# A change to a kernel

A Trainium2 kernel in Tile. Each change is traced through the code before it is run; then its result is given, and at the end why.

## The inputs

From the reference program:

~~~python
D_MODEL = 1024
BATCH = 1
SEQ = 1024
DEPTH = 1
DEC_BATCH = 8
DEC_SEQ = 1
PAST_LEN = 1024
PAGE_SIZE = 128
RW_HEADS = 8
RW_HEAD_DIM = 64
RW_WIDTH = RW_HEADS * RW_HEAD_DIM
DECAY_LORA = 64
AAA_LORA = 64
GATE_LORA = 128
RW_COLS = 3 * RW_WIDTH + DECAY_LORA + AAA_LORA + GATE_LORA
RW_SPLITS = (RW_WIDTH, 2 * RW_WIDTH, 3 * RW_WIDTH, 3 * RW_WIDTH + DECAY_LORA,
             3 * RW_WIDTH + DECAY_LORA + AAA_LORA)
GN_EPS = 64e-5
SWA_HEADS = 8
SWA_KV_HEADS = 2
SWA_GROUPS = SWA_HEADS // SWA_KV_HEADS
SWA_HEAD_DIM = 64
SWA_Q = SWA_HEADS * SWA_HEAD_DIM
SWA_KV = SWA_KV_HEADS * SWA_HEAD_DIM
WINDOW = 128
BLOCK = 128
ROPE_THETA = 500000.0
ROPE_DIM = SWA_HEAD_DIM // 4
MEM_LEN = 256
MEM_HEADS = 4
MEM_HEAD_DIM = 128
MEM_WIDTH = MEM_HEADS * MEM_HEAD_DIM
N_BRANCH = 3
D_FF = 4 * D_MODEL
NORM_EPS = 1e-5
IN_COLS = RW_COLS + SWA_Q + 2 * SWA_KV + MEM_WIDTH + N_BRANCH * D_MODEL
kernel_name = 'hybrid_rwkv7_swa_sink_memxattn_decode_step'
F32 = jnp.float32
~~~

The reference program's inputs, by name, type and shape:

~~~text
x_prompt: float32 [1, 1024, 1024]
x_sample: float32 [8, 1, 1024]
state_rwkv: float32 [1, 8, 8, 64, 64]
state_rwkv_shift: float32 [1, 8, 1792]
cache_swa_k: float32 [1, 8, 128, 2, 64]
cache_swa_v: float32 [1, 8, 128, 2, 64]
cache_mem_k: float32 [1, 8, 256, 4, 128]
cache_mem_v: float32 [1, 8, 256, 4, 128]
mem_prompt: float32 [1, 256, 1024]
norm_mix: float32 [1, 1024]
w_in: float32 [1, 1024, 6144]
rw_mu: float32 [1, 1792]
rw_w0: float32 [1, 512]
rw_w2: float32 [1, 64, 512]
rw_a0: float32 [1, 512]
rw_a2: float32 [1, 64, 512]
rw_g2: float32 [1, 128, 512]
rw_k_k: float32 [1, 512]
rw_k_a: float32 [1, 512]
rw_r_k: float32 [1, 8, 64]
rw_ln_w: float32 [1, 512]
rw_ln_b: float32 [1, 512]
q_norm: float32 [1, 64]
k_norm: float32 [1, 64]
swa_sinks: float32 [1, 8]
mem_norm: float32 [1, 1024]
w_mem_kv: float32 [1, 1024, 1024]
xq_norm: float32 [1, 128]
xk_norm: float32 [1, 128]
w_br_a: float32 [1, 512, 1024]
w_br_b: float32 [1, 512, 1024]
w_br_c: float32 [1, 512, 1024]
w_out: float32 [1, 1024, 1024]
norm_ffn: float32 [1, 1024]
w_up: float32 [1, 1024, 4096]
w_down: float32 [1, 4096, 1024]
~~~

## The kernel

This version passes the check below. Parts that the changes do not touch are left out, as marked.

~~~python
from contextlib import ExitStack
import numpy as np
import concourse.bass as bass
import concourse.tile as tile
from concourse import mybir
from concourse._compat import with_exitstack
F32 = mybir.dt.float32
F32R = mybir.dt.float32r
I32 = mybir.dt.int32
AF = mybir.ActivationFunctionType
ALU = mybir.AluOpType
AX = mybir.AxisListType
PSUM = bass.MemoryType.PSUM
DRAM = bass.MemoryType.DRAM
P = 128
T = 1024
NS = 8
NT = T + NS
D = 1024
KT = D // P
GR = [(0, 384), (384, 384), (768, 264)]
TT = [(i * P, P) for i in range(8)] + [(T, NS)]
RWC = 1792
NRT = RWC // P
Q0, K0, V0, X0, G0 = 1792, 2304, 2432, 2560, 3072
CH = 64
NC_ = T // CH
NEG = -1.0e30
HALF_E = 0.3032653298563167
MAGIC = float(0x5F3759DF)
HQ = NT // 4
CHAIN = {1: 0, 6: 0, 7: 0, 4: 0, 5: 1, 3: 1, 2: 2}
# ... lines 33 to 57 left out
    rs = np.zeros((P, NT), np.float32)
# ... lines 59 to 69 left out
def segments(c0, n):
    out = []
    for g, (s, w) in enumerate(GR):
        a, b = max(c0, s), min(c0 + n, s + w)
        if a < b:
            out.append((g, a - s, a - c0, b - a))
    return out
@with_exitstack
def tile_step(ctx, tc, I, O):
    nc = tc.nc
    V, A, G, PE, SY = nc.vector, nc.scalar, nc.gpsimd, nc.tensor, nc.sync
    cnt = [0]
    def mk(pool, tag, shape, dt=F32, bufs=1):
        cnt[0] += 1
        return pool.tile(list(shape), dt, name=f"{tag}_{cnt[0]}", tag=tag, bufs=bufs)
    cp = ctx.enter_context(tc.tile_pool(name="cp", bufs=1, reuse_waits="tile"))
    ring = ctx.enter_context(tc.tile_pool(name="ring", bufs=1, reuse_waits="tile"))
    hp_, pm_ = ExitStack(), ExitStack()
    hp = hp_.enter_context(tc.tile_pool(name="h", bufs=1, side="right", reuse_waits="tile"))
    pm = pm_.enter_context(tc.tile_pool(name="pm", bufs=1, space=PSUM))
    dr = ctx.enter_context(tc.tile_pool(name="dr", bufs=1, space=DRAM))
    def mm_bank(shape=(P, 512)):
        return mk(pm, "mm", shape, bufs=3)
    def sm_bank(shape=(P, 512)):
        return mk(pm, "sm", shape, bufs=3)
    def cp_bank(shape=(P, 512)):
        return mk(pm, "cp", shape, bufs=2)
    def copy(eng, out, in_):
        if eng is A:
            A.activation(out, in_, AF.Copy)
        else:
            eng.tensor_copy(out, in_)
    def rsqrt(v, y, t):
        V.tensor_scalar(y.bitcast(I32), v.bitcast(I32), 1, None, op0=ALU.logical_shift_right)
        V.tensor_scalar(y.bitcast(I32), y.bitcast(I32), -1.0, MAGIC, op0=ALU.mult, op1=ALU.add)
        for _ in range(3):
            V.tensor_tensor(t, y, y, ALU.mult)
            V.scalar_tensor_tensor(t, t, -0.5, v, ALU.mult, ALU.mult)
            V.scalar_tensor_tensor(y, t, 1.5, y, ALU.add, ALU.mult)
    def const(name, shape):
        t = mk(cp, name, shape)
        SY.dma_start(t, I[name])
        return t
# ... lines 113 to 119 left out
        at = 0
# ... lines 121 to 133 left out
    def wload(src, a, n):
        st = mk(ring, "wst", [P, a, n], F32, 2)
        SY.dma_start(st, src)
        return st
    def wpiece(src, a, n, pool=None, tag="w", hbufs=2, eng=V, st=None):
        st = wload(src, a, n) if st is None else st
        hi = mk(pool or ring, tag + "h", [P, a, n], F32R, hbufs)
        lo = mk(pool or ring, tag + "l", [P, a, n], F32R, hbufs)
        with ExitStack() as held:
            for op in (hold.pop(0) if hold else ()):
                held.enter_context(tc.issue_after(op.ins))
            A.activation(hi, st, AF.Copy)
            last_lo[:] = [eng.tensor_tensor(lo, st, hi.bitcast(F32), ALU.subtract)]
        return hi, lo
    def dense(out, ws, xs, first=True, last=True):
        n = len(ws)
        for k in range(n):
            (wh, wl), (xh, xl) = ws[k], xs[k]
            PE.matmul(out, lhsT=wh, rhs=xh, start=first and k == 0, stop=False)
            PE.matmul(out, lhsT=wh, rhs=xl, start=False, stop=False)
            end = PE.matmul(out, lhsT=wl, rhs=xh, start=False, stop=last and k == n - 1)
        return end
# ... lines 156 to 159 left out
    sp = start.enter_context(tc.tile_pool(name="start", bufs=1, reuse_waits="tile"))
    def norm_tile(pool, xt, rows, gain, on_act, put, bufs=3, fast=False):
        ss = mk(pool, "nss", [P, 3], F32, 3)
        sq, hn = mk(pool, "hsq", [P, D]), mk(pool, "hn", [P, D], F32, bufs)
# ... lines 164 to 176 left out
    def put_x(c0, n):
        def put(b, q):
            for g, off, boff, w in segments(c0, n):
                o = (slice(None), slice(4 * q, 4 * q + 4), slice(off, off + w))
                last[:] = (A.activation(h[g][0][o], b[:, :, boff:boff + w], AF.Copy),
                           V.tensor_tensor(h[g][1][o], b[:, :, boff:boff + w], h[g][0][o].bitcast(F32), ALU.subtract))
        return put
    xts, raw = [], []
# ... lines 185 to 207 left out
    def col(c):
        return pv[:, c:c + 1]
    hsel = const("c_hsel", [P, 2])
    evs = [None, None]
    def in_proj(c0, evac):
        if not hold and evs[0] is not None:
            hold.append((evs[0],))
        w = pre.pop(c0, None) or wpiece(w_in[:, :, c0:c0 + P], KT, P, eng=G)
        for g, (s, n) in enumerate(GR):
            b = mm_bank([P, n])
            dense(b, [(w[0][:, k], w[1][:, k]) for k in range(KT)], [(h[g][0][:, k], h[g][1][:, k]) for k in range(KT)])
            op = evac(g, s, n, b)
        evs[:] = evs[1], op
# ... lines 221 to 230 left out
    todo = list(range(24))
    def gates(n):
        for _ in range(min(n, len(todo))):
            i = todo.pop(0)
            def evac(g, s, w, b):
                gt = mk(hp, "gt", [P, w], F32, 2)
                op = A.activation(gt, b, AF.Tanh, scale=0.5)
                SY.dma_start(gate_d[i, :, s:s + w], gt)
                return op
            in_proj(G0 + i * P, evac)
# ... lines 241 to 248 left out
    ra = rwa.enter_context(tc.tile_pool(name="rwkva", bufs=1, reuse_waits="tile"))
    rk = rw.enter_context(tc.tile_pool(name="rwkvk", bufs=1, side="right", reuse_waits="tile"))
# ... lines 251 to 265 left out
    wh, wl = mk(ra, "lwh", [P, 2, 512], F32R), mk(ra, "lwl", [P, 512], F32R)
# ... lines 267 to 283 left out
    def rw_proj(mt, out):
        z = mk(ra, "z", [P, NT + 1])
        G.memset(z[:, 0:1], 0.0)
        def evac(g, s, n, b):
            return A.activation(z[:, 1 + s:1 + s + n], b, AF.Copy)
        in_proj(mt * P, evac)
        G.tensor_copy(zl[:, :, mt], z[:, T:T + 9])
        V.tensor_tensor(out[:, 0:T], z[:, 0:T], z[:, 1:T + 1], ALU.subtract)
        V.tensor_tensor(out[:, T:NT], shT[:, :, mt], z[:, T + 1:NT + 1], ALU.subtract)
        V.scalar_tensor_tensor(out, out, col(C_MU + mt), z[:, 1:NT + 1], ALU.mult, ALU.add)
# ... lines 294 to 296 left out
    wx = [mk(ra, f"lx{i}", [P, NT], F32R) for i in range(2)]
# ... lines 298 to 303 left out
    A.activation(sg, sg, AF.Tanh, scale=0.5)
    V.tensor_scalar(sg, sg, 0.5, 0.5, op0=ALU.mult, op1=ALU.add)
    def pair_proj(j):
        for mt in (4 + j, j, 8 + j):
            zs = mk(ra, "zso", [P, NT])
            rw_proj(mt, zs)
            SY.dma_start(zs_d[mt], zs)
    pair_proj(0)
    mem_ = ExitStack()
    sp = mem_.enter_context(tc.tile_pool(name="mem", bufs=1, side="right", reuse_waits="tile"))
    def put_mem(t):
        def put(b, q):
            o = (slice(None), slice(4 * q, 4 * q + 4), slice(t * P, t * P + P))
            A.activation(hm[0][o], b, AF.Copy)
            V.tensor_tensor(hm[1][o], b, hm[0][o].bitcast(F32), ALU.subtract)
        return put
# ... lines 320 to 360 left out
    rp = rw.enter_context(tc.tile_pool(name="rwkvb", bufs=1, side="right", reuse_waits="tile"))
    W, Q4, HN = T // 2, T // 4, NC_ // 2
    WS = W + 2 * NS
    def unit(jj, q):
# ... lines 365 to 452 left out
        def ch(t):
            return t[:, 0:W].rearrange("p (c t) -> p c t", t=CH)
# ... lines 455 to 460 left out
        BR, CK = mk(rp, "BR", [P, HN, 2, CH], F32, 2), mk(ra, "CK", [P, HN, 2, CH])
# ... lines 462 to 466 left out
        GM = mk(rp, "GM", [P, HN, 2, P], F32, 2)
# ... lines 468 to 484 left out
        CKT, UV = mk(rp, "CKT", [P, HN, P], F32, 2), mk(rp, "UV", [P, HN, P], F32, 2)
# ... lines 486 to 495 left out
        XW = mk(rp, "XW", [64, 16, 32])
        V.transpose(XW[32:64], gm[0:32, :, 32:64])
        AT = mk(ra, "AT", [P, NT])[:, :1024].rearrange("p (s t) -> p s t", t=32)
        SY.dma_start(AT, a_d[u].rearrange("m k s t -> (m k) s t").unsqueeze(0).to_broadcast([4, 32, 32, 32]))
        X = mk(rp, "X", [P, 8, 32])
# ... lines 501 to 514 left out
        XP = mk(rp, "Y", [32, 16, 32])
# ... lines 516 to 528 left out
        Y = mk(rp, "Y", [P, 4, P])
# ... lines 530 to 532 left out
        for cc in range(4):
            ST = [states[2 * jj + e] for e in range(2)]
# ... lines 535 to 569 left out
        st = mk(rp, "gst", [P, 8, 6])
# ... lines 571 to 596 left out
        st = SY.dma_start(oa_d[pr, :, t0:t0 + Q4].rearrange("j p n -> p j n"), bv[:, 0:W].rearrange("p (j n) -> p j n", j=2))
# ... lines 598 to 600 left out
    def flush(gen):
        for _ in gen:
            pass
    units = [unit(jj, q) for jj in range(2) for q in range(4)]
    FILL = [lambda: pair_proj(2), lambda: pair_proj(3)] + [lambda i=i: gates((2, 2, 2, 2, 2)[i]) for i in range(5)]
# ... lines 606 to 620 left out
    xa = ms_.enter_context(tc.tile_pool(name="xatta", bufs=1, reuse_waits="tile"))
# ... lines 622 to 626 left out
        def evac(g, s, n, b):
            A.activation(xsq[:, s:s + n], b, AF.Square)
            return A.activation(xg[:, s:s + n], b, AF.Copy, scale=col(C_XN))
# ... lines 630 to 656 left out
    xm = smp_.enter_context(tc.tile_pool(name="xsmp", bufs=1, side="right", reuse_waits="tile"))
    xp = ms_.enter_context(tc.tile_pool(name="xattb", bufs=1, side="right", reuse_waits="tile"))
    def xunit(hd, u, xh, xl, sn):
# ... lines 660 to 688 left out
        SY.dma_start(oc_d[hd, :, u * 256:u * 256 + 256], oc)
    def skewed(units, lag=(0, 1, 2)):
        live, now = [], 0
        def advance():
            for q in list(live):
                if now - q[1] in lag and next(q[0], "end") == "end":
                    live.remove(q)
        for g in units:
            live.append((g, now))
            advance()
            now += 1
        while live:
            advance()
            now += 1
# ... lines 703 to 717 left out
    def rwkv_sample():
# ... lines 719 to 726 left out
        def bk(i):
            return vec[:, i].unsqueeze(1).to_broadcast([P, 8, 64])
# ... lines 729 to 749 left out
        Y = mk(xm, "kc", [NS, 512], F32, 5)
        SY.dma_start(Y, ys_d)
        st = mk(xm, "gst", [NS, 8, 6])
        ag = mk(xm, "gag", [NS, 8, 2])
        for i in range(8):
            V.bn_stats(st[:, i], Y[:, i * 64:i * 64 + 64])
            V.bn_aggr(ag[:, i], st[:, i])
        vv = mk(xm, "gvv", [NS, 3, 8])
        V.tensor_scalar(vv[:, 0], ag[:, :, 1], 64e-5, None, op0=ALU.add)
# ... lines 759 to 771 left out
    def xunits():
        for hd in range(4):
            for u in range(4):
                yield xunit(hd, u, *heads[hd])
                side_step(smp, 1)
            gates((1, 1, 1, 1)[hd])
    def xsample():
# ... lines 779 to 789 left out
        sT = mk(xm, "sT", [P, 2, NS, 4])
        late = None
        for i in range(NS):
            qb = mk(xm, "qb", [P, 4, P], F32, 2)
            SY.dma_start(qb, xs_d[i].rearrange("(h d) -> h d", d=P).partition_broadcast(P))
            for mt in range(2):
                yield
                if late:
                    V.tensor_reduce(late[0], late[1], AX.X, ALU.add)
                kc = mk(xm, "kc", [P, 4, P], F32, 5)
                SY.dma_start(kc, I["cache_mem_k"][0, i, mt * P:(mt + 1) * P])
                G.tensor_tensor(kc, kc, qb, ALU.mult)
                late = (sT[:, mt, i], kc)
        yield
        V.tensor_reduce(late[0], late[1], AX.X, ALU.add)
        yield
        b = sm_bank([32, 2, P])
# ... lines 807 to 812 left out
        A.activation(es, b, AF.Exp, bias=sv[:, 4:5], scale=sv[:, 1:2], accum_out=sv[:, 5:6])
# ... lines 814 to 822 left out
        for i in range(NS):
            for mt in range(2):
# ... lines 825 to 831 left out
                if mt == 0:
                    V.tensor_copy(ocs[:, :, i], b)
                else:
                    V.tensor_tensor(ocs[:, :, i], ocs[:, :, i], b, ALU.add)
        SY.dma_start(oc_d[:, :, T:NT].rearrange("h p n -> p h n"), ocs)
    def both():
        r, x = rwkv_sample(), xsample()
        for _ in r:
            next(x, None)
            yield
            next(x, None)
            yield
        for _ in x:
            yield
    smp = both()
    pins = [None, None]
    def side_step(gen, n=1):
        with tc.issue_after(pins[0].ins), tc.issue_after(pins[1].ins):
            for _ in range(n):
                next(gen, None)
    skewed(xunits(), (0, 1, 2))
    ms_.close()
    ob_d = mk(dr, "ob", [4, P, NT])
    sw, swe = ExitStack(), ExitStack()
    ba = swe.enter_context(tc.tile_pool(name="swaa", bufs=1, reuse_waits="tile"))
    bp = sw.enter_context(tc.tile_pool(name="swab", bufs=1, side="right", reuse_waits="tile"))
    kf, ksq = mk(ba, "qf", [P, NT], F32, 2), mk(ba, "qsq", [P, NT])
    rc, rsn = mk(ba, "rc", [P, NT]), mk(ba, "rs", [P, NT])
    SY.dma_start(rc, I["c_rc"])
    SY.dma_start(rsn, I["c_rs"])
# ... lines 862 to 871 left out
    def rope(t):
        for hh in (0, 64):
            SY.dma_start(rot[hh:hh + 8], t[hh + 8:hh + 16])
            SY.dma_start(rot[hh + 8:hh + 16], t[hh:hh + 8])
        V.tensor_tensor(rot, rot, rsn, ALU.mult)
        V.tensor_tensor(t, t, rc, ALU.mult)
        V.tensor_tensor(t, t, rot, ALU.add)
    def head_norm(sq, ntile, post):
        sb = sm_bank([P, 9, 2])
        for i, (c0, n) in enumerate(TT[:ntile]):
            PE.matmul(sb[:n, i], lhsT=sq[:, c0:c0 + n], rhs=hsel, start=True, stop=True)
        sn = mk(bp, "sn", [P, 3, 9, 2], F32, 2)
# ... lines 884 to 891 left out
    def evac_k(g, s, n, b):
        A.activation(ksq[:, s:s + n], b, AF.Square)
        return A.activation(kf[:, s:s + n], b, AF.Copy, scale=col(C_KN))
    in_proj(K0, evac_k)
    sn = head_norm(ksq, 9, 1.0)
    for q in range(3):
        tl = TT[4 * q:4 * q + 4]
        c0, n = tl[0][0], sum(w for _, w in tl)
        b = sm_bank([P, 512])
        for i, (s, w) in enumerate(tl):
            for hh in range(2):
                PE.matmul(b[hh * 64:hh * 64 + 64, s - c0:s - c0 + w],
# ... lines 904 to 906 left out
    KH, KL = mk(bp, "KH", [P, 2, T], F32R), mk(bp, "KL", [P, 2, T], F32R)
# ... lines 908 to 916 left out
    def evac_v(g, s, n, b):
        return A.activation(vf[:, s:s + n], b, AF.Copy)
    in_proj(V0, evac_v)
    G.tensor_copy(vn, vf[:, T:NT])
    VB = mk(bp, "VB", [P, 8, 2, 2, 64], F32R)
# ... lines 922 to 940 left out
    V.tensor_copy(stail, b)
    for i, nm in enumerate(("cache_swa_k", "cache_swa_v")):
        G.dma_start(O[10 + i][0, :, P - 1].rearrange("b a d -> b (a d)"), stail[:, i])
    qs, qss = mk(bp, "qs", [P, NS, 4]), mk(bp, "qss", [P, NS, 4])
    def qtile(j):
        kv = j // 2
        qf, qsq = mk(ba, "qf", [P, NT], F32, 2), mk(ba, "qsq", [P, NT])
        def evac(g, s, n, b):
            A.activation(qsq[:, s:s + n], b, AF.Square)
            return A.activation(qf[:, s:s + n], b, AF.Copy, scale=col(C_QN))
# ... lines 951 to 953 left out
        QH = mk(bp, "QH", [P, 2, T], F32R, 2)
# ... lines 955 to 965 left out
    def qunit(j, n, QH, sn, nsn, ob):
# ... lines 967 to 969 left out
        for a in range(2):
            qc = slice(n * P, n * P + P)
            PE.matmul(b[:, a], lhsT=QH[:, a, qc], rhs=KH[:, kv, k0:k0 + 256], start=True, stop=False)
            PE.matmul(b[:, a], lhsT=QH[:, a, qc], rhs=KL[:, kv, k0:k0 + 256], start=False, stop=False)
            pins[0] = PE.matmul(b[:, a], lhsT=identr, rhs=maskr[:, min(n, 1)], start=False, stop=True)
        mx = mk(bp, "mx", [P, 5, 2], F32, 6)
        pins[1] = V.tensor_reduce(mx[:, 0], b, AX.X, ALU.max)
# ... lines 977 to 988 left out
        yield
        nk = 2 if n else 1
        b = sm_bank([P, 2, 2, P])
        for t in range(nk):
# ... lines 993 to 1008 left out
    def qunits():
        tiles = [qtile(0)]
        for j in range(4):
            if j < 3:
                tiles.append(qtile(j + 1))
            else:
                flush(smp)
                swe.close()
                ep.append(early.enter_context(tc.tile_pool(name="branch", bufs=1, reuse_waits="tile")))
                outs.append(split_out(ep[0], oc_d))
            for n in range(8):
                yield qunit(j, n, *tiles[j])
# ... lines 1021 to 1025 left out
    def ssample():
# ... lines 1027 to 1041 left out
        yield
        prod = mk(xm, "prod", [P, NS, 4])
        V.tensor_tensor(prod, qs, kn.unsqueeze(2).to_broadcast([P, NS, 4]), ALU.mult)
        sT = mk(xm, "sT2", [P, 64])
        for kv in range(2):
# ... lines 1047 to 1053 left out
        for kv in range(2):
            hr = slice(kv * 64, kv * 64 + 64)
            b = sm_bank([64, 2])
            for x, t in enumerate((prod, qss)):
                PE.matmul(b[kv * 32:kv * 32 + 32, x:x + 1], lhsT=t[hr].rearrange("p b g -> p (b g)"), rhs=ones[hr],
                          start=True, stop=True)
# ... lines 1060 to 1066 left out
        PE.transpose(b, sT, ident)
        s = mk(xm, "ss", [64, 130])
        V.tensor_scalar(s[:, 0:128], b, rw_[:, 3:4], None, op0=ALU.mult)
        V.tensor_tensor(s[:, 128:129], rw_[:, 0:1], rw_[:, 3:4], ALU.mult)
# ... lines 1071 to 1074 left out
        A.activation(s, s, AF.Exp, bias=rw_[:, 5:6], accum_out=rw_[:, 6:7])
        vt = []
        for q in range(2):
            vc = mk(xm, "kc", [P, 4, P], F32, 5)
            SY.dma_start(vc, vpast[:, 4 * q:4 * q + 4])
            vt.append(vc)
        yield
        V.reciprocal(rw_[:, 7:8], rw_[:, 6:7])
# ... lines 1083 to 1108 left out
        SY.dma_start(ob_d[:, :, T:NT].rearrange("j p n -> p j n"), obs)
    early = ExitStack()
    outs, ep = [], []
    def split_out(pool, d, x=""):
        oh, ol = [mk(pool, f"o{c}{x}", [P, 4, NT], F32R) for c in "hl"]
        for j in range(4):
            st = mk(ring, "wst", [P, NT], F32, 2)
            SY.dma_start(st, d[j])
            with tc.issue_after(pins[1].ins):
                A.activation(oh[:, j], st, AF.Copy)
                V.tensor_tensor(ol[:, j], st, oh[:, j].bitcast(F32), ALU.subtract)
        return oh, ol
    smp3 = ssample()
    skewed(qunits(), (0, 1, 2))
    flush(smp3)
    sw.close()
    smp_.close()
    br_ = ExitStack()
    mp = br_.enter_context(tc.tile_pool(name="merge", bufs=1, reuse_waits="tile"))
    tot = [mk(mp, f"tot{m}", [P, NT]) for m in range(KT)]
    gates(24)
    hp_.close()
    mg_ = ExitStack()
    mg = mg_.enter_context(tc.tile_pool(name="merged", bufs=1, side="right", reuse_waits="tile"))
    mh, ml = [mk(mg, f"m{c}", [P, KT, NT], F32R) for c in "hl"]
    for i, (d, nm, gi) in enumerate(((oc_d, "w_br_c", 16), (oa_d, "w_br_a", 0), (ob_d, "w_br_b", 8))):
        if i == 0:
            outs.append(split_out(mp, oa_d, 1))
        oh, ol = outs[i]
        wbr = I[nm][0].rearrange("(k p) n -> p k n", p=P)
        for m in range(KT):
            if i == 1 and m == 4:
                outs.append(split_out(ep[0], ob_d))
            if m % 2 == 0:
                w = wpiece(wbr[:, :, m * P:(m + 2) * P], 4, 2 * P)
            c = slice(m % 2 * P, m % 2 * P + P)
            gt = mk(mp, "gl", [P, NT], F32, 2) if i else tot[m]
            SY.dma_start(gt, gate_d[gi + m])
            for g, (s, n) in enumerate(GR):
                b = mm_bank([P, n])
                dense(b, [(w[0][:, k, c], w[1][:, k, c]) for k in range(4)],
# ... lines 1150 to 1153 left out
                if i == 2:
                    A.activation(mh[:, m, s:s + n], tot[m][:, s:s + n], AF.Copy, scale=0.5)
                    V.scalar_tensor_tensor(ml[:, m, s:s + n], tot[m][:, s:s + n], 0.5, mh[:, m, s:s + n].bitcast(F32),
                                           ALU.mult, ALU.subtract)
    br_.close()
    early.close()
    pm_.close()
    def sbuf(name, side=None):
        st = ctx.enter_context(ExitStack())
        return st, st.enter_context(tc.tile_pool(name=name, bufs=1, side=side, reuse_waits="tile"))
    pz = ctx.enter_context(tc.tile_pool(name="pz", bufs=1, space=PSUM))
    cb = [sbuf("cb0")[1], None]
    pp = sbuf("pp")[1]
    def bank(c):
        return mk(pz, f"z{c}", [P, 2, 512], bufs=1 if c else 2)
    def low(lo, x, hi):
        V.tensor_tensor(lo, x, hi.bitcast(F32), ALU.subtract)
    def parts(t):
        return t.rearrange("p (l s n) -> p l s n", l=2, s=2)
    right = {}
    def factor(key, s, i, x):
        hi, lo = mk(cb[s], f"h{i}", [P, HQ], F32R, 4), mk(cb[s], f"l{i}", [P, HQ], F32R, 4)
        A.activation(hi, x, AF.Copy)
        low(lo, x, hi)
        right[key, s, i] = hi, lo
    def sums(b11, b12, b21, b22, t1, t2, eng):
        eng.tensor_tensor(t1, b12, b11, ALU.subtract)
        eng.tensor_tensor(t2, b22, t1, ALU.subtract)
        eng.tensor_tensor(b12, b22, b12, ALU.subtract)
        return {1: b11, 5: t1, 6: t2, 2: b21, 3: b22, 7: b12, 4: b21}
    def put_all(f, put, eng):
        for i in (1, 5, 6, 2, 3, 7, 4):
            if i == 4:
                eng.tensor_tensor(f[4], f[2], f[6], ALU.subtract)
            put(i, f[i])
    x1_d = mk(dr, "x1", [KT, P, NT])
    wout = I["w_out"][0].rearrange("(k p) n -> p k n", p=P)
    wo1_, wo1 = sbuf("wo1")
    wo0_, wo0 = sbuf("wo0")
    tt = mk(wo1, "t", [P, 2, HQ])
    rb = mk(wo1, "rb", [P, 2, HQ])
    xs = [[mk(w, f"x{m}", [P, 2, HQ]) for m in range(KT)] for w in (wo0, wo1)]
    accs = [mk(w, "acc", [P, 2, HQ]) for w in (wo0, wo1)]
    def out_pass(p):
        x, acc = xs[p], accs[p]
        for m in range(KT):
            w = wpiece(wout[:, :, m * P:(m + 1) * P], KT, P)
            SY.dma_start(x[m], parts(xT_d[m])[:, :, p])
            yield last_lo[0]
            z = bank(0)
            for l in range(2):
                c = (2 * l + p) * HQ
                dense(z[:, l, :HQ], [(w[0][:, k], w[1][:, k]) for k in range(KT)],
                      [(mh[:, k, c:c + HQ], ml[:, k, c:c + HQ]) for k in range(KT)])
            V.tensor_tensor(x[m], z[:, :, :HQ], x[m], ALU.add)
            SY.dma_start(parts(x1_d[m])[:, :, p], x[m])
            if m == 0:
                A.activation(acc, x[m], AF.Square)
            else:
                sq = mk(wo0, "sq", [P, 2, HQ], F32, 1)
                A.activation(sq, x[m], AF.Square)
                V.tensor_tensor(acc, acc, sq, ALU.add)
    def second_norm(p):
        x, acc = xs[p], accs[p]
        N3 = HQ // 3
        z = bank(2)
        for i in range(6):
            PE.matmul(z[:N3, 0, i:i + 1], lhsT=acc[:, i // 3, i % 3 * N3:i % 3 * N3 + N3], rhs=ones, start=True, stop=True)
        sn = mk(wo1, "sn", [N3, 3, 6], F32, 2)
        V.tensor_scalar(sn[:, 0], z[:N3, 0, :6], 1.0 / D, 1e-5, op0=ALU.mult, op1=ALU.add)
        rsqrt(sn[:, 0], sn[:, 1], sn[:, 2])
        yield
        z = bank(2)
        for i in range(6):
            PE.matmul(z[:, i // 3, i % 3 * N3:i % 3 * N3 + N3], lhsT=sn[:, 1, i:i + 1].to_broadcast([N3, P]),
                      rhs=ident[:N3, :N3], start=True, stop=True)
        A.activation(rb, z[:, :, :HQ], AF.Copy)
        yield
        def norm(m):
            V.scalar_tensor_tensor(x[m], x[m], col(C_FN + m), rb, ALU.mult, ALU.mult)
        def blocks(k):
            return [x[m][:, l] for m in (k, k + 4) for l in range(2)]
        if p == 0:
            for k in range(4):
                norm(k)
                norm(k + 4)
                f = sums(*blocks(k), tt[:, 0], tt[:, 1], G)
                put_all(f, lambda i, v: factor(k, p, i, v), G)
                yield
        else:
            for k in range(4):
                norm(k)
                factor(k, p, 1, x[k][:, 0])
            f = []
            for k in range(4):
                norm(k + 4)
                t = ubt()
                f.append(sums(*blocks(k), t[:, 0], t[:, 1], G))
            for i in (5, 6, 3, 7, 2, 4):
                for k in range(4):
                    if i == 4:
                        G.tensor_tensor(f[k][4], f[k][2], f[k][6], ALU.subtract)
                    factor(k, p, i, f[k][i])
    for _ in out_pass(0):
        pass
    norm = second_norm(0)
    for m, op in enumerate(out_pass(1)):
        if m > 1:
            with tc.issue_after(op.ins):
                next(norm, None)
    for _ in norm:
        pass
    wo0_.close()
    mg_.close()
    u_d = mk(dr, "u", [32, P, NT])
    wup = I["w_up"][0].rearrange("(k p) n -> p k n", p=P)
    wdn = I["w_down"][0].rearrange("(k p) n -> p k n", p=P)
    cb[1] = sbuf("cb1", "right")[1]
    ub = [sbuf("ub", "right")[1]]
    pb_, pb = sbuf("pb", "right")
    up_, up = sbuf("up", "right")
    cnt_u, feeds = [0], {}
    def ubt(shape=(P, 2, HQ)):
        cnt_u[0] += 1
        return mk(ub[cnt_u[0] % len(ub)], "ub", shape, F32, 4)
    def stream(units, load, block, keys, done, slots, lead=None, after=None):
        seq = []
        for u in range(units + 1):
            for i in (1, 5, 4, 6, 2, 3, 7) if u or not lead else (1, 5, 6, 3, 7, 2):
                if i == 4 and u > 0:
                    seq.append((u - 1, 4))
                elif i != 4 and u < units:
                    seq.append((u, i))
        free = list(slots)
        raw, ws, left, zt = {0: load(0)}, {}, {}, {}
        if not lead:
            raw[1] = load(1)
        at = [0]
        def add(u, i, x, y, op):
            s = ws[u, i] = mk(pp, "sw", [P, len(keys(u)), P], F32, 3)
            k = 0
            for q in raw[u]:
                v, w = [block(q, *z) if type(z) is tuple else None for z in (x, y)]
                n = (v if v is not None else w).shape[1]
                v, w = [z[:, k:k + n] if b is None else b for z, b in ((x, v), (y, w))]
                G.tensor_tensor(s[:, k:k + n], v, w, op)
                k += n
        def segs(t, u, x):
            if type(x) is not tuple:
                return [(t, x)]
            out, k = [], 0
            for b in raw[u]:
                v = block(b, *x)
                out.append((t[:, k:k + v.shape[1]], v))
                k += v.shape[1]
            return out
        def fill():
            while at[0] < len(seq) and seq[at[0]][0] in raw and free:
                u, i = seq[at[0]]
                at[0] += 1
                if i == 5:
                    add(u, 5, (1, 0), (1, 1), ALU.add)
                    add(u, 6, ws[u, 5], (0, 0), ALU.subtract)
                    add(u, 3, (0, 1), ws[u, 6], ALU.subtract)
                elif i == 7:
                    add(u, 7, (0, 0), (1, 0), ALU.subtract)
                x = {1: (0, 0), 2: (0, 1), 4: (1, 1)}.get(i)
                x = ws[u, i] if x is None else x
                sl = free.pop(0)
                t = mk(sl[0], sl[1], [P, 2, len(keys(u)), P], F32R, sl[2])
                for (hi, v), (lo, _) in zip(segs(t[:, 0], u, x), segs(t[:, 1], u, x)):
                    A.activation(hi, v, AF.Copy)
                    low(lo, v, hi)
                left[u, i] = t, sl
                if i == 4 and u + 2 < units:
                    raw[u + 2] = load(u + 2)
        def prod(u, i, ss):
            c = CHAIN[i]
            if (u, c) not in zt:
                zt[u, c] = bank(c)
            z, t = zt[u, c], left[u, i][0]
            go = i in (1, 5, 2)
            ks = keys(u)
            nk = len(ks)
            for k in range(nk):
                for q, (a, b) in enumerate(((0, 0), (0, 1), (1, 0))):
                    for s in ss:
                        op = PE.matmul(z[:, s, :HQ], lhsT=t[:, a, k], rhs=right[ks[k], s, i][b], start=go and k + q == 0,
                                  stop=q == 2 and k == nk - 1, skip_group_check=not go)
            done(u, i, z[:, ss[0]:ss[-1] + 1, :HQ], slice(ss[0], ss[-1] + 1))
            return op
        def release(u, i):
            free.append(left[u, i][1])
            fill()
        fill()
        n = 0
        if lead:
            for n, (u, i) in enumerate(seq[:6]):
                with tc.issue_after(prod(u, i, (0,)).ins):
                    lead(n)
            raw[1] = load(1)
            for u, i in seq[:6]:
                prod(u, i, (1,))
                release(u, i)
            n = 6
        while n < len(seq):
            u, i = seq[n]
            prod(u, i, (0, 1))
            release(u, i)
            if after:
                after(u, i)
            n += 1
    cv, us = {}, {}
    wsx, tf = [], []
    def load_up(u):
        t = [mk(*((wsx[1], "wsx") if u % 2 else (ring, "wst")), [P, KT, P], F32, 2) for _ in range(2)]
        for i in range(2):
            SY.dma_start(t[i], wup[:, :, (2 * u + i) * P:(2 * u + i + 1) * P])
        return [t]
    def done_up(u, i, z, ss):
        if i in (1, 5, 6):
            if (u, i) not in cv:
                cv[u, i] = mk(up, "cv", [P, 2, HQ], F32, 5)
            A.activation(cv[u, i][:, ss], z, AF.Copy)
            return
        a, l = {2: (0, 0), 3: (0, 1), 7: (1, 1), 4: (1, 0)}[i]
        if (u, i) not in us:
            us[u, i] = mk(up, "us", [P, 2, HQ], F32, 3)
        o = us[u, i][:, ss]
        if i == 4:
            A.activation(o, z, AF.Relu)
            V.tensor_tensor(o, o, o, ALU.mult)
        else:
            c = cv[u, {2: 1, 3: 6, 7: 5}[i]][:, ss]
            V.tensor_tensor(c, z, c, ALU.add)
            V.scalar_tensor_tensor(o, c, 0.0, c, ALU.max, ALU.mult)
        if ss.stop == 2:
            SY.dma_start(parts(u_d[2 * u + a])[:, l], us[u, i])
    def feed(r, early=False):
        b = []
        for j in range(2):
            for l in range(2):
                b.append(ubt())
                SY.dma_start(b[-1], parts(u_d[2 * r + j])[:, l])
        t1, t2 = [mk(tf[1], "tf", [P, 2, HQ], F32, 4) if early else ubt() for _ in range(2)]
        feeds[r] = sums(*b, t1, t2, G)
    def feed_put(r):
        def put(i, x):
            for s in range(2):
                factor(("u", r), s, i, x[:, s])
        return put
    def after_up(u, i):
        if u == 13 and i == 4:
            feed(0, True)
            feed(1, True)
        if u == 15:
            for r in range(2):
                f = feeds[r]
                feed_put(r)(i, f[i])
                if i == 2:
                    G.tensor_tensor(f[4], f[2], f[6], ALU.subtract)
    norm = second_norm(1)
    def lead(n):
        if n in (1, 4):
            next(norm)
        if n == 5:
            for _ in norm:
                pass
            wo1_.close()
            ub.append(sbuf("ub2")[1])
            wsx[:] = sbuf("wsx")
            tf[:] = sbuf("tf", "right")
    rs = [(ring, "wh", 2), (ring, "wl", 2)]
    stream(16, load_up, lambda t, a, j: t[a][:, 4 * j:4 * j + 4], lambda u: range(4), done_up,
           rs + [(pb, "pa", 1)] + rs + [(pb, "pb", 1)], lead, after_up)
    wsx[0].close()
    x1 = []
    dp = [sbuf("down0")[1]]
    def load_x1(n):
        if len(x1) == 2:
            for st in (tf[0], up_, pb_):
                st.close()
            dp.append(sbuf("down1", "right")[1])
            ub.append(sbuf("ub3", "right")[1])
        for m in range(len(x1), len(x1) + n):
            x1.append(mk(dp[-1], f"x{m}", [P, NT]))
            SY.dma_start(x1[m], x1_d[m])
    SZ = (2, 3, 3, 3, 3, 2)
    pairs = [range(sum(SZ[:c]), sum(SZ[:c + 1])) for c in range(len(SZ))]
    def load_dn(u):
        r, c = pairs[u // 4], u % 4 * 256
        t = [mk(ring, "wst", [P, 4, 256], F32, 2)]
        SY.dma_start(t[0], wdn[:, 2 * r[0]:2 * r[0] + 4, c:c + 256])
        if len(r) == 3:
            t.append(mk(dp[1], "wx", [P, 2, 256], F32, 2))
            SY.dma_start(t[1], wdn[:, 2 * r[2]:2 * r[2] + 2, c:c + 256])
        return t
    def done_dn(u, i, z, ss):
        a, l = {1: (0, 0), 2: (0, 0), 5: (1, 1), 7: (1, 1), 6: (0, 1), 3: (0, 1), 4: (1, 0)}[i]
        c = parts(x1[2 * (u % 4) + a])[:, l]
        V.tensor_tensor(c, z, c, ALU.add)
    fq = []
    def feeding(r):
        feed(r)
        f = feeds[r]
        for i in (1, 5, 6, 2, 3, 7, 4):
            if i == 4:
                G.tensor_tensor(f[4], f[2], f[6], ALU.subtract)
            feed_put(r)(i, f[i])
            yield True
    def after(u, i):
        if u < 2 and i == 3:
            load_x1(2)
        c, j = u // 4, u % 4
        if c + 1 < len(SZ):
            ahead = [r for r in pairs[c + 1] if r - 4 < pairs[c][0]]
            late = [r for r in pairs[c + 1] if r not in ahead]
            if j < len(ahead) and i == 1:
                fq.append(feeding(ahead[j]))
            while fq and next(fq[0], None) is None:
                fq.pop(0)
            if j == 2 and i == 1:
                for r in late:
                    feed(r)
            if j == 3:
                for r in late:
                    f = feeds[r]
                    feed_put(r)(i, f[i])
                    if i == 2:
                        G.tensor_tensor(f[4], f[2], f[6], ALU.subtract)
        if c == len(SZ) - 1 and i in (3, 4):
            m = 2 * j + (i == 4)
            z = bank(2)
            zz = z.rearrange("p l (t n) -> p (l t) n", n=P)
            for t in range(8):
                PE.transpose(zz[:, t], x1[m][:, t * P:(t + 1) * P], ident)
            yt = mk(ring, "wst", [P, 8, P], F32, 2)
            A.activation(yt, zz, AF.Copy)
            SY.dma_start(O[0][0, :, m * P:(m + 1) * P].rearrange("(t p) d -> p t d", p=P), yt)
            if m % 4 == 3:
                z = bank(2)
                for q in range(4):
                    PE.transpose(z[:NS, 0, q * P:(q + 1) * P], x1[m - 3 + q][:, T:NT], ident)
                yt = ubt((NS, 512))
                A.activation(yt, z[:NS, 0], AF.Copy)
                SY.dma_start(O[1].rearrange("b s d -> (b s) d")[:, (m - 3) * P:(m + 1) * P], yt)
    load_x1(2)
    load_x1(2)
    for r in pairs[0][2:]:
        for _ in feeding(r):
            pass
    stream(4 * len(SZ), load_dn, lambda t, a, j: t.rearrange("p (r j) (i n) -> p r j i n", j=2, i=2)[:, :, j, a],
           lambda u: [("u", r) for r in pairs[u // 4]], done_dn, rs + rs, after=after)
_INS = ["x_prompt", "x_sample", "state_rwkv", "state_rwkv_shift", "cache_swa_k", "cache_swa_v", "cache_mem_k",
        "cache_mem_v", "mem_prompt", "norm_mix", "w_in", "rw_mu", "rw_w0", "rw_w2", "rw_a0", "rw_a2", "rw_g2",
        "rw_k_k", "rw_k_a", "rw_r_k", "rw_ln_w", "rw_ln_b", "q_norm", "k_norm", "swa_sinks", "mem_norm", "w_mem_kv",
        "xq_norm", "xk_norm", "w_br_a", "w_br_b", "w_br_c", "w_out", "norm_ffn", "w_up", "w_down"]
_OUTS = [(1, 1024, 1024), (8, 1, 1024), (1, 1, 8, 64, 64), (1, 1, 1792), (1, 1, 128, 2, 64), (1, 1, 128, 2, 64),
         (1, 1, 256, 4, 128), (1, 1, 256, 4, 128), (1, 8, 8, 64, 64), (1, 8, 1792), (1, 8, 128, 2, 64),
         (1, 8, 128, 2, 64)]
def kernel(**inputs):
    import concourse.bacc as bacc
    from concourse.bass_utils import run_bass_kernel_spmd
    nc = bacc.Bacc("TRN2", target_bir_lowering=False, num_devices=1)
    arrays, ins, outs = {}, {}, []
    for name, a in list({n: inputs[n] for n in _INS}.items()) + list(consts().items()):
        a = np.ascontiguousarray(a)
        arrays[f"in_{name}"] = a
        ins[name] = nc.dram_tensor(f"in_{name}", a.shape, mybir.dt.from_np(a.dtype), kind="ExternalInput").ap()
    for i, shape in enumerate(_OUTS):
        outs.append(nc.dram_tensor(f"out_{i}", shape, F32, kind="ExternalOutput").ap())
    with tile.TileContext(nc) as tc:
        tile_step(tc, ins, outs)
    r = run_bass_kernel_spmd(nc, [arrays], core_ids=[0])
    return tuple(r.results[0][f"out_{i}"] for i in range(len(_OUTS)))
~~~

## The check

Each version is built for the chip and then run in the instruction-level simulator with its race detector on. The run must end, and the outputs must be finite and agree with the reference within bounds. A version can fail by a data race, a semaphore race, a deadlock, NaN or inf, wrong values, a read of memory that it has not written, or a refusal by the build. The simulator fills memory that was never written with NaN and refuses most reads of bytes that still belong to an earlier tile. Tile gives a tile its slot at its first write; tiles of one tag take their slots in the order in which the code first writes them, while other ready work may be reordered; a deadlock over slots is found when the kernel is built.

## Change 1, to the kernel above

~~~diff
--- before.py
+++ after.py
@@ -1171,11 +1171,22 @@
     def parts(t):
         return t.rearrange("p (l s n) -> p l s n", l=2, s=2)
     right = {}
-    def factor(key, s, i, x):
-        hi, lo = mk(cb[s], f"h{i}", [P, HQ], F32R, 4), mk(cb[s], f"l{i}", [P, HQ], F32R, 4)
+    twos = {}
+    def factor_tiles(c, i):
+        return [mk(cb[c], f"{x}{i}", [P, 2, HQ], F32R, 2) for x in "hl"]
+    def factor(k, s, i, x):
+        if (k // 2, s, i) not in twos:
+            twos[k // 2, s, i] = factor_tiles(s, i)
+        hi, lo = [t[:, k % 2] for t in twos[k // 2, s, i]]
         A.activation(hi, x, AF.Copy)
         low(lo, x, hi)
-        right[key, s, i] = hi, lo
+        right[k, s, i] = hi, lo
+    def factor_u(r, i, x):
+        hi, lo = factor_tiles(r % 2, i)
+        A.activation(hi, x, AF.Copy)
+        low(lo, x, hi)
+        for s in range(2):
+            right[("u", r), s, i] = hi[:, s], lo[:, s]
     def sums(b11, b12, b21, b22, t1, t2, eng):
         eng.tensor_tensor(t1, b12, b11, ALU.subtract)
         eng.tensor_tensor(t2, b22, t1, ALU.subtract)
@@ -1265,7 +1276,7 @@
         pass
     wo0_.close()
     mg_.close()
-    u_d = mk(dr, "u", [32, P, NT])
+    u_d = mk(dr, "u", [16, 7, P, 2, HQ])
     wup = I["w_up"][0].rearrange("(k p) n -> p k n", p=P)
     wdn = I["w_down"][0].rearrange("(k p) n -> p k n", p=P)
     cb[1] = sbuf("cb1", "right")[1]
@@ -1273,27 +1284,49 @@
     pb_, pb = sbuf("pb", "right")
     up_, up = sbuf("up", "right")
     cnt_u, feeds = [0], {}
+    NU = 16
+    SZ = (2, 3, 3, 3, 3, 2)
+    pairs = [range(sum(SZ[:c]), sum(SZ[:c + 1])) for c in range(len(SZ))]
+    ORDER = (1, 5, 6, 2, 3, 7, 4)
     def ubt(shape=(P, 2, HQ)):
         cnt_u[0] += 1
         return mk(ub[cnt_u[0] % len(ub)], "ub", shape, F32, 4)
-    def stream(units, load, block, keys, done, slots, lead=None, after=None):
+    def load(u):
+        if u < NU:
+            t = [mk(*((wsx[1], "wsx") if u % 2 else (ring, "wst")), [P, KT, P], F32, 2) for _ in range(2)]
+            for i in range(2):
+                SY.dma_start(t[i], wup[:, :, (2 * u + i) * P:(2 * u + i + 1) * P])
+            return [t]
+        u -= NU
+        r, c = pairs[u // 4], u % 4 * 256
+        t = [mk(ring, "wst", [P, 4, 256], F32, 2)]
+        SY.dma_start(t[0], wdn[:, 2 * r[0]:2 * r[0] + 4, c:c + 256])
+        if len(r) == 3:
+            t.append(mk(dp[1], "wx", [P, 2, 256], F32, 2))
+            SY.dma_start(t[1], wdn[:, 2 * r[2]:2 * r[2] + 2, c:c + 256])
+        return t
+    def block(u, t, a, j):
+        if u < NU:
+            return t[a][:, 4 * j:4 * j + 4]
+        return t.rearrange("p (r j) (i n) -> p r j i n", j=2, i=2)[:, :, j, a]
+    def keys(u):
+        return range(4) if u < NU else [("u", r) for r in pairs[(u - NU) // 4]]
+    def stream(units, done, slots, lead, after):
         seq = []
         for u in range(units + 1):
-            for i in (1, 5, 4, 6, 2, 3, 7) if u or not lead else (1, 5, 6, 3, 7, 2):
+            for i in (1, 5, 4, 6, 2, 3, 7) if u else (1, 5, 6, 3, 7, 2):
                 if i == 4 and u > 0:
                     seq.append((u - 1, 4))
                 elif i != 4 and u < units:
                     seq.append((u, i))
         free = list(slots)
         raw, ws, left, zt = {0: load(0)}, {}, {}, {}
-        if not lead:
-            raw[1] = load(1)
         at = [0]
         def add(u, i, x, y, op):
             s = ws[u, i] = mk(pp, "sw", [P, len(keys(u)), P], F32, 3)
             k = 0
             for q in raw[u]:
-                v, w = [block(q, *z) if type(z) is tuple else None for z in (x, y)]
+                v, w = [block(u, q, *z) if type(z) is tuple else None for z in (x, y)]
                 n = (v if v is not None else w).shape[1]
                 v, w = [z[:, k:k + n] if b is None else b for z, b in ((x, v), (y, w))]
                 G.tensor_tensor(s[:, k:k + n], v, w, op)
@@ -1303,13 +1336,16 @@
                 return [(t, x)]
             out, k = [], 0
             for b in raw[u]:
-                v = block(b, *x)
+                v = block(u, b, *x)
                 out.append((t[:, k:k + v.shape[1]], v))
                 k += v.shape[1]
             return out
         def fill():
-            while at[0] < len(seq) and seq[at[0]][0] in raw and free:
+            while at[0] < len(seq) and seq[at[0]][0] in raw:
                 u, i = seq[at[0]]
+                ok = [sl for sl in free if u < NU or sl[0] is ring]
+                if not ok:
+                    return
                 at[0] += 1
                 if i == 5:
                     add(u, 5, (1, 0), (1, 1), ALU.add)
@@ -1319,14 +1355,17 @@
                     add(u, 7, (0, 0), (1, 0), ALU.subtract)
                 x = {1: (0, 0), 2: (0, 1), 4: (1, 1)}.get(i)
                 x = ws[u, i] if x is None else x
-                sl = free.pop(0)
+                sl = ok[0]
+                free.remove(sl)
                 t = mk(sl[0], sl[1], [P, 2, len(keys(u)), P], F32R, sl[2])
                 for (hi, v), (lo, _) in zip(segs(t[:, 0], u, x), segs(t[:, 1], u, x)):
                     A.activation(hi, v, AF.Copy)
                     low(lo, v, hi)
                 left[u, i] = t, sl
-                if i == 4 and u + 2 < units:
-                    raw[u + 2] = load(u + 2)
+                if i == 4:
+                    split.add(u)
+                    if u + 2 < units:
+                        raw[u + 2] = load(u + 2)
         def prod(u, i, ss):
             c = CHAIN[i]
             if (u, c) not in zt:
@@ -1346,39 +1385,27 @@
             free.append(left[u, i][1])
             fill()
         fill()
-        n = 0
-        if lead:
-            for n, (u, i) in enumerate(seq[:6]):
-                with tc.issue_after(prod(u, i, (0,)).ins):
-                    lead(n)
-            raw[1] = load(1)
-            for u, i in seq[:6]:
-                prod(u, i, (1,))
-                release(u, i)
-            n = 6
-        while n < len(seq):
-            u, i = seq[n]
+        for n, (u, i) in enumerate(seq[:6]):
+            with tc.issue_after(prod(u, i, (0,)).ins):
+                lead(n)
+        raw[1] = load(1)
+        for u, i in seq[:6]:
+            prod(u, i, (1,))
+            release(u, i)
+        for u, i in seq[6:]:
             prod(u, i, (0, 1))
             release(u, i)
-            if after:
-                after(u, i)
-            n += 1
-    cv, us = {}, {}
-    wsx, tf = [], []
-    def load_up(u):
-        t = [mk(*((wsx[1], "wsx") if u % 2 else (ring, "wst")), [P, KT, P], F32, 2) for _ in range(2)]
-        for i in range(2):
-            SY.dma_start(t[i], wup[:, :, (2 * u + i) * P:(2 * u + i + 1) * P])
-        return [t]
+            after(u, i)
+    cv, us, tq, split = {}, {}, {}, set()
+    wsx, tf, dp, x1 = [], [], [], []
     def done_up(u, i, z, ss):
         if i in (1, 5, 6):
             if (u, i) not in cv:
-                cv[u, i] = mk(up, "cv", [P, 2, HQ], F32, 5)
+                cv[u, i] = mk(up, "cv", [P, 2, HQ], F32, 4)
             A.activation(cv[u, i][:, ss], z, AF.Copy)
             return
-        a, l = {2: (0, 0), 3: (0, 1), 7: (1, 1), 4: (1, 0)}[i]
         if (u, i) not in us:
-            us[u, i] = mk(up, "us", [P, 2, HQ], F32, 3)
+            us[u, i] = mk(up, "us", [P, 2, HQ], F32, 6)
         o = us[u, i][:, ss]
         if i == 4:
             A.activation(o, z, AF.Relu)
@@ -1387,31 +1414,51 @@
             c = cv[u, {2: 1, 3: 6, 7: 5}[i]][:, ss]
             V.tensor_tensor(c, z, c, ALU.add)
             V.scalar_tensor_tensor(o, c, 0.0, c, ALU.max, ALU.mult)
-        if ss.stop == 2:
-            SY.dma_start(parts(u_d[2 * u + a])[:, l], us[u, i])
-    def feed(r, early=False):
-        b = []
-        for j in range(2):
-            for l in range(2):
-                b.append(ubt())
-                SY.dma_start(b[-1], parts(u_d[2 * r + j])[:, l])
-        t1, t2 = [mk(tf[1], "tf", [P, 2, HQ], F32, 4) if early else ubt() for _ in range(2)]
-        feeds[r] = sums(*b, t1, t2, G)
-    def feed_put(r):
-        def put(i, x):
-            for s in range(2):
-                factor(("u", r), s, i, x[:, s])
-        return put
-    def after_up(u, i):
-        if u == 13 and i == 4:
-            feed(0, True)
-            feed(1, True)
-        if u == 15:
-            for r in range(2):
-                f = feeds[r]
-                feed_put(r)(i, f[i])
-                if i == 2:
-                    G.tensor_tensor(f[4], f[2], f[6], ALU.subtract)
+        if ss.stop < 2:
+            return
+        o = us[u, i]
+        def put(k, t):
+            SY.dma_start(u_d[u, k - 1], t)
+        def diff(k, x, y, t=None):
+            t = mk(up, "us", [P, 2, HQ], F32, 6) if t is None else t
+            G.tensor_tensor(t, x, y, ALU.subtract)
+            tq[u, k] = t
+            put(k, t)
+        if i == 2:
+            put(1, o)
+        if i in (2, 3) and {(u, 2), (u, 3)} <= us.keys():
+            diff(5, us[u, 3], us[u, 2])
+        if i in (7, 3, 2) and {(u, 7), (u, 3)} <= us.keys() and (u, 5) in tq and (u, 6) not in tq:
+            put(3, us[u, 7])
+            diff(6, us[u, 7], tq[u, 5])
+            diff(7, us[u, 7], us[u, 3], us[u, 3])
+        if i == 4:
+            put(2, o)
+            diff(4, o, tq[u, 6])
+    def feed(r, i):
+        feeds[r, i] = ubt()
+        SY.dma_start(feeds[r, i], u_d[r, i - 1])
+    def feed_put(r, i):
+        factor_u(r, i, feeds.pop((r, i)))
+    def load_x1(n):
+        if not x1:
+            wsx[0].close()
+            dp.append(sbuf("down0")[1])
+        if len(x1) == 2:
+            for st in (tf[0], up_, pb_):
+                st.close()
+            ub.remove(tf[1])
+            dp.append(sbuf("down1", "right")[1])
+            ub.append(sbuf("ub3", "right")[1])
+        for m in range(len(x1), len(x1) + n):
+            x1.append(mk(dp[-1], f"x{m}", [P, NT]))
+            SY.dma_start(x1[m], x1_d[m])
+    def done_dn(u, i, z, ss):
+        a, l = {1: (0, 0), 2: (0, 0), 5: (1, 1), 7: (1, 1), 6: (0, 1), 3: (0, 1), 4: (1, 0)}[i]
+        c = parts(x1[2 * (u % 4) + a])[:, l]
+        V.tensor_tensor(c, z, c, ALU.add)
+    def done(u, i, z, ss):
+        done_up(u, i, z, ss) if u < NU else done_dn(u - NU, i, z, ss)
     norm = second_norm(1)
     def lead(n):
         if n in (1, 4):
@@ -1423,64 +1470,54 @@
             ub.append(sbuf("ub2")[1])
             wsx[:] = sbuf("wsx")
             tf[:] = sbuf("tf", "right")
-    rs = [(ring, "wh", 2), (ring, "wl", 2)]
-    stream(16, load_up, lambda t, a, j: t[a][:, 4 * j:4 * j + 4], lambda u: range(4), done_up,
-           rs + [(pb, "pa", 1)] + rs + [(pb, "pb", 1)], lead, after_up)
-    wsx[0].close()
-    x1 = []
-    dp = [sbuf("down0")[1]]
-    def load_x1(n):
-        if len(x1) == 2:
-            for st in (tf[0], up_, pb_):
-                st.close()
-            dp.append(sbuf("down1", "right")[1])
-            ub.append(sbuf("ub3", "right")[1])
-        for m in range(len(x1), len(x1) + n):
-            x1.append(mk(dp[-1], f"x{m}", [P, NT]))
-            SY.dma_start(x1[m], x1_d[m])
-    SZ = (2, 3, 3, 3, 3, 2)
-    pairs = [range(sum(SZ[:c]), sum(SZ[:c + 1])) for c in range(len(SZ))]
-    def load_dn(u):
-        r, c = pairs[u // 4], u % 4 * 256
-        t = [mk(ring, "wst", [P, 4, 256], F32, 2)]
-        SY.dma_start(t[0], wdn[:, 2 * r[0]:2 * r[0] + 4, c:c + 256])
-        if len(r) == 3:
-            t.append(mk(dp[1], "wx", [P, 2, 256], F32, 2))
-            SY.dma_start(t[1], wdn[:, 2 * r[2]:2 * r[2] + 2, c:c + 256])
-        return t
-    def done_dn(u, i, z, ss):
-        a, l = {1: (0, 0), 2: (0, 0), 5: (1, 1), 7: (1, 1), 6: (0, 1), 3: (0, 1), 4: (1, 0)}[i]
-        c = parts(x1[2 * (u % 4) + a])[:, l]
-        V.tensor_tensor(c, z, c, ALU.add)
-    fq = []
+            ub.append(tf[1])
+    fq, due = [], []
     def feeding(r):
-        feed(r)
-        f = feeds[r]
-        for i in (1, 5, 6, 2, 3, 7, 4):
+        for i in ORDER:
+            feed(r, i)
+        for i in ORDER:
+            feed_put(r, i)
+            yield True
+    def late(rs):
+        todo = [(r, i) for i in ORDER for r in rs]
+        for f in todo[:PLACES]:
+            feed(*f)
+        due[:] = todo[PLACES:]
+    def late_put(rs, i):
+        for r in rs:
+            feed_put(r, i)
+        for _ in rs:
+            if due:
+                feed(*due.pop(0))
+    PLACES = 11
+    def after_up(u, i):
+        if u == 13 and i == 4:
+            late(range(2))
+        if u == 15:
+            if i == 7:
+                assert 15 in split
+                load_x1(2)
+            late_put(range(2), i)
             if i == 4:
-                G.tensor_tensor(f[4], f[2], f[6], ALU.subtract)
-            feed_put(r)(i, f[i])
-            yield True
+                load_x1(2)
     def after(u, i):
+        if u < NU:
+            return after_up(u, i)
+        u -= NU
         if u < 2 and i == 3:
             load_x1(2)
         c, j = u // 4, u % 4
         if c + 1 < len(SZ):
             ahead = [r for r in pairs[c + 1] if r - 4 < pairs[c][0]]
-            late = [r for r in pairs[c + 1] if r not in ahead]
+            rest = [r for r in pairs[c + 1] if r not in ahead]
             if j < len(ahead) and i == 1:
                 fq.append(feeding(ahead[j]))
             while fq and next(fq[0], None) is None:
                 fq.pop(0)
             if j == 2 and i == 1:
-                for r in late:
-                    feed(r)
+                late(rest)
             if j == 3:
-                for r in late:
-                    f = feeds[r]
-                    feed_put(r)(i, f[i])
-                    if i == 2:
-                        G.tensor_tensor(f[4], f[2], f[6], ALU.subtract)
+                late_put(rest, i)
         if c == len(SZ) - 1 and i in (3, 4):
             m = 2 * j + (i == 4)
             z = bank(2)
@@ -1497,13 +1534,8 @@
                 yt = ubt((NS, 512))
                 A.activation(yt, z[:NS, 0], AF.Copy)
                 SY.dma_start(O[1].rearrange("b s d -> (b s) d")[:, (m - 3) * P:(m + 1) * P], yt)
-    load_x1(2)
-    load_x1(2)
-    for r in pairs[0][2:]:
-        for _ in feeding(r):
-            pass
-    stream(4 * len(SZ), load_dn, lambda t, a, j: t.rearrange("p (r j) (i n) -> p r j i n", j=2, i=2)[:, :, j, a],
-           lambda u: [("u", r) for r in pairs[u // 4]], done_dn, rs + rs, after=after)
+    rs = [(ring, "wh", 2), (ring, "wl", 2)]
+    stream(NU + 4 * len(SZ), done, rs + [(pb, "pa", 1)] + rs + [(pb, "pb", 1)], lead, after)
 _INS = ["x_prompt", "x_sample", "state_rwkv", "state_rwkv_shift", "cache_swa_k", "cache_swa_v", "cache_mem_k",
         "cache_mem_v", "mem_prompt", "norm_mix", "w_in", "rw_mu", "rw_w0", "rw_w2", "rw_a0", "rw_a2", "rw_g2",
         "rw_k_k", "rw_k_a", "rw_r_k", "rw_ln_w", "rw_ln_b", "q_norm", "k_norm", "swa_sinks", "mem_norm", "w_mem_kv",
~~~

### Trace

1. The hunks in order.
   - `factor`, `factor_tiles`, `factor_u`: tags `h{i}`/`l{i}` in `cb[0]`, `cb[1]` become `[P, 2, HQ]` with bufs 2. `factor_u(r)` uses `cb[r % 2]`.
   - `u_d` becomes `[16, 7, P, 2, HQ]`.
   - `load`, `block`, `keys` join the up units (0 to 15) and down units (16 to 39).
   - `stream`: one sequence, one lead phase, slots filtered for down units, and a `split` set.
   - `done_up`: `cv` bufs 5 to 4, `us` bufs 3 to 6, and the differences are now formed on GpSimd.
   - `feed`, `feed_put` and `load_x1` are rewritten, `done_dn` is moved up, and `done` is new.
   - `lead` also adds the `tf` pool to `ub`; `late`, `late_put`, `after` are rewritten, and there is a single call of `stream`.

2. Factor tiles. Four keys at two per tile make two tiles per tag in each pool: 2 x 2 x 258 x 4 = 4128 bytes, as four single tiles had. `factor_u(0)` takes `cb[0]`'s first slot and `factor_u(1)` takes `cb[1]`'s first. Keys 0 and 1 of product i are last read by `prod(15, i, ...)`. `late_put(range(2), i)` runs in `after(15, i)`, behind that product. Later `r` reuses the slot of `r - 4`, as before. This holds.

3. Sequence. Unit 0 gives `(0,1) (0,5) (0,6) (0,3) (0,7) (0,2)`. Unit 1 gives `(1,1) (1,5) (0,4) (1,6) (1,2) (1,3) (1,7)`. At the join the order is `(15,7) (16,1) (16,5) (15,4) (16,6)`. Is `right["u", 0]` present for `(16,1)`? `after(15,1)` puts product 1 of both keys, and the others follow in the same way; `(16,4)` comes after `(15,4)`.

4. Slots at the join. Six slots exist, four of them in `ring`. After `release(15,7)` all six are available to `(16,1)`, `(16,5)`, `(15,4)` and what follows. Two ring slots serve the first two and `(15,4)` may take any, so `assert 15 in split` holds. Tags are allocated and released in sequence order, so no slot wait turns back on itself.

5. Raw loads. `load(16)` is called in the fill of `(14,4)`, after the last block read of `raw[14]`, and takes one `wst` slot. `load(17)` takes the other. `load(20)` needs `dp[1]`, which the second `load_x1` opens at `(15,4)`, well before the fill of `(18,4)`. No fault here.

6. The `us` tiles in an ordinary unit u. First writes are us2, us3, tq5, us7, tq6, us4, tq4: seven per unit over six slots. us3 is last touched by the in-place `diff(7, us[u, 7], us[u, 3], us[u, 3])`, before us4 is allocated. tq6 is read by `diff(4, o, tq[u, 6])`, two allocations after its own. In the order 2, 3, 7, 4 each test fires once: at i = 3 diff 5, at i = 7 diffs 6 and 7, at i = 4 diff 4. The ordinary units are consistent.

7. The `us` tiles in unit 0. Does the test `{(u, 2), (u, 3)} <= us.keys()` mean that both tiles are complete? The lead loop runs `prod(u, i, (0,))` for all of `seq[:6]`.
   - Trip n = 3 allocates `us[0, 3]` and writes `[:, 0:1]`. n = 4 does so for `us[0, 7]` and n = 5 for `us[0, 2]`.
   - Each returns at `if ss.stop < 2: return`, since `ss` is `slice(0, 1)`.
   - After the loop all three keys exist and each tile holds half 0 only.

8. The second loop runs `prod(u, i, (1,))` in the same order 1, 5, 6, 3, 7, 2. At `(0,3)` `ss` is `slice(1, 2)`, so half 1 of `us[0, 3]` is written and the function goes on. The key test is true because of the lead phase. `diff(5, us[u, 3], us[u, 2])` therefore issues `G.tensor_tensor(t, x, y, ALU.subtract)` over the whole `[P, 2, HQ]` of both tiles. Half 1 of `us[0, 2]` is written only by `(0,2)`, two products later. Tile orders accesses by trace order, so it makes that later write wait for this read. The read meets 258 columns per partition that this tile never received.

9. Can another write have supplied those bytes? `us[0, 2]` is among the first three tiles of tag `us` in the `up` pool, so no earlier `us` tile filled its slot. The bytes are either never written (NaN) or left from an earlier pool on the right side; both are bad reads. The old code had no such read: it stored each whole tile in its own turn with `ss.stop == 2`.

10. What follows from it. At `(0,7)` tq5 exists, so `diff(6, ...)` takes the bad half and `diff(7, ...)` overwrites `us[0, 3]` with us7 - us3. At `(0,2)` diff 5 runs again with that overwritten `us[0, 3]`. Even with harmless bytes, products 5 and 6 of unit 0, and 4 through tq6, would be wrong.

11. The feeds. `second_norm(1)` makes `cnt_u` 4. `late(range(2))` takes counts 5 to 15 and the due ones 16 to 18; with `ub = [ub, ub2, tf]` each reuse falls on a tile already put. `after(16,1)` starts `feeding(2)` with counts 19 to 25. Counts 20 and 23 fall in `tf` (23 % 3 = 2), for products 5 and 3.

12. `after(16,5)` puts product 5. Then `after(15,4)` calls `load_x1(2)`, which closes `tf[0]`, while `feed_put(2, 3)` reads count 23 only at `after(16,3)`. That is a use of a tile after its pool is closed. How the builder treats this is not shown, so it counts as a second danger.

13. Unit 0's `cv` tiles: 1, 5 and 6 are live through the lead phase, three of four slots. The next unit's 1 comes as the fourth. Its 5 reuses the slot of one of unit 0's three tiles, which `(0,3)`, `(0,7)` and `(0,2)` have already read. This closes.

14. Weighing. The read in step 8 is fixed by program order and happens on every schedule, near the start of the up projection. The closed `tf` pool of step 12 comes much later. The bad read also yields NaN or wrong values downstream, but the read itself comes first. The forecast is failure by a read of memory that was never written or still holds another tile's data.

Verdict before the run: it reads memory that it has not written, or goes out of bounds (chance of passing: 3 in 100).

### Result

The version read memory that it had not written, or went out of bounds.

~~~text
RuntimeError: Attempt to read data for sbuf tensor us_2121_14154 (id: 1438) accessed memory that's potentially conflicting with
  - qb_1298_8194 (line 84, id: 906)
~~~

## Trying a fix

Steps 7 to 9 found it: us_2121_14154 is likely us[0, 2], its second half unwritten and still qb_1298_8194's bytes. The tests must count finished tiles, not allocated keys. Step 12's closed pool needs tf[1] out of ub before feeding(2) draws places.

~~~diff
--- before.py
+++ after.py
@@ -1397,5 +1397,5 @@
             release(u, i)
             after(u, i)
-    cv, us, tq, split = {}, {}, {}, set()
+    cv, us, tq, split, whole = {}, {}, {}, set(), set()
     wsx, tf, dp, x1 = [], [], [], []
     def done_up(u, i, z, ss):
@@ -1417,4 +1417,5 @@
         if ss.stop < 2:
             return
+        whole.add((u, i))
         o = us[u, i]
         def put(k, t):
@@ -1427,7 +1428,7 @@
         if i == 2:
             put(1, o)
-        if i in (2, 3) and {(u, 2), (u, 3)} <= us.keys():
+        if i in (2, 3) and {(u, 2), (u, 3)} <= whole:
             diff(5, us[u, 3], us[u, 2])
-        if i in (7, 3, 2) and {(u, 7), (u, 3)} <= us.keys() and (u, 5) in tq and (u, 6) not in tq:
+        if i in (7, 3, 2) and {(u, 7), (u, 3)} <= whole and (u, 5) in tq and (u, 6) not in tq:
             put(3, us[u, 7])
             diff(6, us[u, 7], tq[u, 5])
@@ -1444,9 +1445,9 @@
         if not x1:
             wsx[0].close()
+            ub.remove(tf[1])
             dp.append(sbuf("down0")[1])
         if len(x1) == 2:
             for st in (tf[0], up_, pb_):
                 st.close()
-            ub.remove(tf[1])
             dp.append(sbuf("down1", "right")[1])
             ub.append(sbuf("ub3", "right")[1])
~~~

Unit 0 now forms differences 5, 6 and 7 once, at (0,2), from whole tiles; ordinary units keep their order. Counts 19 to 25 alternate over ub2 and ub: four places in ub2, three in ub, all already put, while count 18 keeps the last. Count 17 leaves tf before it closes. No pool grows. The remaining risk is a later fault at the join that the early stop hid. Chance of passing: 83 in 100.

The patched version passed the check.

The check passes, and the guards on `whole` cure the early read. The patched version was not run on a chip. The move of `ub.remove(tf[1])` was not tested alone, so it is unproven. Its price is `tf`'s places for counts 19 to 25. "likely us[0, 2]" stays open: in the failing version the store `put(3, us[u, 7])` also read an unfinished tile.

## Why change 1 failed

The rule, from the message and the check, is that most reads of a tile in bytes that the tile has not yet written are refused, this subtract's among them, whether the bytes were never written or still belong to an earlier tile. A key in `us` shows allocation, not completion.

Before the change each tile was stored alone, under `if ss.stop == 2:`, when complete.

A chip would be harmed (not run): by the code, stale bytes enter unit 0's stored operands, and the second `diff(5, ...)` uses an overwritten `us[0, 3]`.

The trace in hindsight. The forecast was right, decided by steps 7 to 9.

Step 10 is false: "At `(0,7)` tq5 exists, so `diff(6, ...)` takes the bad half". Differences 6 and 7 already fire at (0,3), since `us[0, 7]` is a key and tq5 was just made; at (0,7) tq6 exists, so nothing fires.

Step 4 is false: "After `release(15,7)` all six are available". `release` frees one slot; `fill` has already given others to products ahead.

Step 12's late read recounts correctly: in the failing version count 23 lies in `tf`, and is read at (16,3) after the close. The patched version keeps these feeds out of `tf`, but no run shows that the check would have objected. The result also settles step 9: the bytes were an earlier pool's.

To carry over. When a change makes an action depend on several tiles, and a first phase fills each tile only in part, check that the guard tests completion of every part that the action reads and not that the tile exists; then walk the special first unit in its own product order.
